# A change to a kernel

A Trainium2 kernel in Tile. Each change is traced through the code before it is run; then its result is given, and at the end why.

## The inputs

From the reference program:

~~~python
D_MODEL = 2048
BATCH = 1
SEQ = 512
DEPTH = 1
D_MIX = D_MODEL
D_RWKV = D_MIX // 2
RWKV_HEAD = 64
RWKV_HEADS = D_RWKV // RWKV_HEAD
D_POOL = D_MIX - D_RWKV
POOL_WINDOWS = (2, 4, 8, 16)
N_POOL_GROUPS = len(POOL_WINDOWS)
POOL_GROUP = D_POOL // N_POOL_GROUPS
DECAY_LORA = max(32, int(round(1.8 * D_RWKV ** 0.5 / 32)) * 32)
AAA_LORA = max(32, int(round(1.8 * D_RWKV ** 0.5 / 32)) * 32)
GATE_LORA = max(32, int(round(0.6 * D_RWKV ** 0.8 / 32)) * 32)
RWKV_SPLITS = (D_RWKV, 2 * D_RWKV, 3 * D_RWKV, 3 * D_RWKV + DECAY_LORA, 3 * D_RWKV + DECAY_LORA + AAA_LORA)
N_RWKV_COLS = 3 * D_RWKV + DECAY_LORA + AAA_LORA + GATE_LORA
D_IN = N_RWKV_COLS + D_POOL
D_FF = ((8 * D_MODEL // 3 + 255) // 256) * 256
CONV_WIDTH = 3
N_MOD = 6
RMS_EPS = 1e-6
GN_EPS = 64e-5
L2_EPS = 1e-12
kernel_name = 'hymba_rwkv7_pool_convffn_adaln'
_drawn_inputs = setup_inputs
def setup_inputs(seed: int = 0) -> dict:
    key = jax.random.key(seed)
    ks = jax.random.split(key, 27)
    L = DEPTH
    def nrm(k, shape, scale):
        return jax.random.normal(k, shape, jnp.float32) * scale
    ratio = jnp.arange(D_RWKV, dtype=jnp.float32) / (D_RWKV - 1)
    w0 = (-7.0 + 5.0 * ratio ** 0.85 + 0.5)[None, :] + nrm(ks[5], (L, D_RWKV), 0.1)
    return {
        'x': nrm(ks[0], (BATCH, SEQ, D_MODEL), 1.0),
        'c': nrm(ks[1], (BATCH, D_MODEL), 1.0),
        'w_ada': nrm(ks[2], (L, D_MODEL, N_MOD * D_MODEL), D_MODEL ** -0.5),
        'b_ada': nrm(ks[3], (L, N_MOD * D_MODEL), 0.01),
        'norm1_g': 1.0 + nrm(ks[4], (L, D_MODEL), 0.05),
        'w_in': nrm(ks[6], (L, D_MODEL, D_IN), D_MODEL ** -0.5),
        'mu_shift': jax.random.uniform(ks[7], (L, N_RWKV_COLS), jnp.float32),
        'w0': w0,
        'w2': nrm(ks[8], (L, DECAY_LORA, D_RWKV), 0.5 * DECAY_LORA ** -0.5),
        'a0': nrm(ks[9], (L, D_RWKV), 0.1),
        'a2': nrm(ks[10], (L, AAA_LORA, D_RWKV), AAA_LORA ** -0.5),
        'g2': nrm(ks[11], (L, GATE_LORA, D_RWKV), GATE_LORA ** -0.5),
        'k_k': 0.85 + nrm(ks[12], (L, D_RWKV), 0.05),
        'k_a': 1.0 + nrm(ks[13], (L, D_RWKV), 0.05),
        'r_k': nrm(ks[14], (L, RWKV_HEADS, RWKV_HEAD), 0.1),
        'ln_x_w': 1.0 + nrm(ks[15], (L, D_RWKV), 0.05),
        'ln_x_b': nrm(ks[16], (L, D_RWKV), 0.01),
        'pool_w': nrm(ks[17], (L, N_POOL_GROUPS, POOL_GROUP, POOL_GROUP), POOL_GROUP ** -0.5),
        'pool_b': nrm(ks[18], (L, N_POOL_GROUPS, POOL_GROUP), 0.01),
        'pool_scale': 1.0 + nrm(ks[19], (L, D_POOL), 0.05),
        'w_out': nrm(ks[20], (L, D_MIX, D_MODEL), D_MIX ** -0.5),
        'norm2_g': 1.0 + nrm(ks[21], (L, D_MODEL), 0.05),
        'w_up': nrm(ks[22], (L, D_MODEL, 2 * D_FF), D_MODEL ** -0.5),
        'conv_w': nrm(ks[23], (L, CONV_WIDTH, 2 * D_FF), CONV_WIDTH ** -0.5),
        'conv_b': nrm(ks[24], (L, 2 * D_FF), 0.01),
        'w_down': nrm(ks[25], (L, D_FF, D_MODEL), D_FF ** -0.5),
        'norm_f_g': 1.0 + nrm(ks[26], (D_MODEL,), 0.05),
    }
def setup_inputs(seed=0):
    import zlib
    import numpy as np
    out = dict(_drawn_inputs(seed))
    spreads = {}
    factors = {'b_ada': 3.512,
     'w2': 2.745,
     'a0': 5.366,
     'ln_x_w': 4.883,
     'ln_x_b': 46.041,
     'pool_b': 8.0,
     'pool_scale': 2.686,
     'conv_b': 8.0}
    for name, (base, spread) in spreads.items():
        noise = np.random.default_rng([zlib.crc32(name.encode()), seed]).standard_normal(out[name].shape)
        drawn = base * np.exp(spread * noise) if base else spread * noise
        out[name] = jnp.asarray(drawn.astype(out[name].dtype))
    for name, factor in factors.items():
        out[name] = (out[name] * factor).astype(out[name].dtype)
    return out
~~~

## The kernel

This version passes the check below. Parts that the changes do not touch are left out, as marked.

~~~python
from contextlib import ExitStack
import numpy as np
import concourse.bass as bass
import concourse.tile as tile
from concourse import mybir
from concourse._compat import with_exitstack
F32 = mybir.dt.float32
F32R = mybir.dt.float32r
BF16 = mybir.dt.bfloat16
AF = mybir.ActivationFunctionType
ALU = mybir.AluOpType
PSUM = bass.MemoryType.PSUM
P = 128
T = 512
D = 2048
KT = D // P
# ... lines 17 to 22 stand in the diff
COLS = {}
_n = 0
for _name, _w in (
    ("b_ada", 96), ("n1", 16), ("n2", 16), ("nf", 16), ("mu", 27), ("w0", 8), ("a0", 8),
    ("kk", 8), ("ka", 8), ("rk", 8), ("lnw", 8), ("lnb", 8), ("pb", 8), ("psc", 8),
    ("cw", 264), ("cb", 88),
):
    COLS[_name] = _n
    _n += _w
NCOL = _n
WIN_ORDER = ["T0", "T1", "T2", "r0", "k0", "v0", "u0", "u1"]
for _p in range(1, NP):
# ... lines 35 to 37 left out
def block_kernel(ctx, tc, a, out, stop=None, dbg=None):
    nc = tc.nc
    V, S, G, PE = nc.vector, nc.scalar, nc.gpsimd, nc.tensor
    cp = ctx.enter_context(tc.tile_pool(name="const", bufs=1))
    actp = ctx.enter_context(tc.tile_pool(name="act", bufs=1))
    wp = ctx.enter_context(tc.tile_pool(name="wts", bufs=2))
    vec = cp.tile([P, NCOL], F32, tag="vec", name="vec")
    nc.sync.dma_start(vec, a["vec"][:, :])
# ... lines 46 to 62 stand in the diff
        return vec[:, COLS[name] + lo : COLS[name] + hi]
    eps = cp.tile([P, 3], F32, tag="eps", name="eps")
    nc.gpsimd.memset(eps[:, 0:1], 1e-6)
    nc.gpsimd.memset(eps[:, 1:2], 64e-5)
    nc.gpsimd.memset(eps[:, 2:3], 0.0)
    drv = cp.tile([P, 27 + 8 + 8], F32, tag="drv", name="drv")
    V.tensor_scalar(drv[:, 0:27], cols("mu", 0, 27), -1.0, 1.0, op0=ALU.mult, op1=ALU.add)
    V.tensor_scalar(drv[:, 27:35], cols("ka", 0, 8), -1.0, 1.0, op0=ALU.mult, op1=ALU.add)
    V.tensor_mul(drv[:, 35:43], cols("pb", 0, 8), cols("psc", 0, 8))
    mod = cp.tile([P, 96], F32, tag="mod", name="mod")
    gsc1 = cp.tile([P, KT], F32, tag="gsc1", name="gsc1")
# ... lines 74 to 91 stand in the diff
        lo = actp.tile([P, T], F32R, tag=f"al{k}", name=f"al{k}")
        V.tensor_tensor(lo, src, hi[:, :].bitcast(F32), op=ALU.subtract)
        return hi, lo
    def rms_scale(pool, pss):
        std = pool.tile([P, T], F32, tag="std", name="std", bufs=1)
        S.activation(std, pss, AF.Sqrt, bias=eps[:, 0:1], scale=1.0 / D)
        rstd = pool.tile([P, T], F32, tag="rstd", name="rstd", bufs=1)
        V.reciprocal(rstd, std)
        return rstd
    mixd = [tc.dram_tile([P, T], F32, name=f"mixd{i}") for i in range(16)]
    first = {}
    p0ctx = ExitStack()
# ... lines 104 to 110 stand in the diff
            xt = p0.tile([P, 2, T], F32, tag=f"x{i}", name=f"x{i}")
            nc.sync.dma_start(xt, a["xT"][:, 2 * i : 2 * i + 2, :])
            xs += [xt[:, 0, :], xt[:, 1, :]]
        with tc.tile_pool(name="ps00", bufs=1, space=PSUM) as ps00:
            pst = ps00.tile([P, T], F32, tag="st", name="pst")
            for k in range(KT):
                sq = p0.tile([P, T], F32, tag="sq", name="sq", bufs=2)
                S.activation(sq, xs[k], AF.Square)
                PE.matmul(pst, ones, sq, start=k == 0, stop=k == KT - 1)
            rstd = rms_scale(p0, pst)
        ps0ctx = ExitStack()
        ps0 = ps0ctx.enter_context(tc.tile_pool(name="ps0", bufs=1, space=PSUM))
        pf = [ps0.tile([P, T], F32, tag=f"pf{i}", name=f"pf{i}") for i in range(8)]
        H = []
        for k in range(KT):
            for part in (1, 0):
                j = part * 16 + k
                wa = p0.tile([P, D], F32, tag="wa", name="wa", bufs=4)
                nc.sync.dma_start(wa, a["ada1"][j, :, :])
                jk = p0.tile([P, D], BF16, tag="jk", name="jk", bufs=1)
                V.scalar_tensor_tensor(jk, wa, 1.0, cb, op0=ALU.mult, op1=ALU.mult,
                                       accum_out=mod[:, j : j + 1])
            V.scalar_tensor_tensor(gsc1[:, k : k + 1], mod[:, 16 + k : 17 + k], b1p[:, k : k + 1],
                                   col("n1", k), op0=ALU.add, op1=ALU.mult)
            V.tensor_add(mod[:, k : k + 1], mod[:, k : k + 1], col("b_ada", k))
            V.tensor_mul(xs[k], xs[k], rstd)
# ... lines 137 to 146 stand in the diff
        if True:
            def shift(ps, m, dst):
                S.activation(dst, ps, AF.Copy, scale=drv[:, m : m + 1])
# ... lines 150 to 156 stand in the diff
            xg1 = ra.tile([P, T], F32, tag="xg1", name="xg1")
            shift(pf[1], 25, xg1)
            S.activation(xg1, xg1, AF.Sigmoid)
# ... lines 160 to 171 stand in the diff
            ps0ctx.close()
    def pool_group(gi):
        win = WINS[gi]
        zs = []
        for i in range(2):
            cur = upad[i]
            lo = 1
# ... lines 179 to 185 stand in the diff
                lo += step
                nb += 1
            z = ring("z")
            V.scalar_tensor_tensor(z, cur[:, 16:], 1.0 / win, upad[i][:, 16:], op0=ALU.mult, op1=ALU.subtract)
            V.tensor_mul(z[:, 0:win], cur[:, 16 : 16 + win], prec[:, 0:win])
# ... lines 191 to 247 stand in the diff
        cs = ra.tile([P, NC, 129], F32, tag="sg", name="cs", bufs=2)
        V.tensor_tensor_scan(cs[:, :, :].rearrange("p c t -> p (c t)"), scanm[:, :, :].rearrange("p c t -> p (c t)"),
                             sg[:, :, :].rearrange("p c t -> p (c t)"), 0.0, op0=ALU.mult, op1=ALU.add)
        mid = ra.tile([P, NC, 1], F32, tag="mid", name="mid", bufs=2)
        V.tensor_copy(mid, cs[:, :, 64:65])
        V.tensor_sub(cs, cs, mid[:, :, :].to_broadcast([P, NC, 129]))
        ep = ra.tile([P, NC, 129], F32, tag="ep", name="ep")
# ... lines 255 to 318 stand in the diff
        for s in range(14, -1, -1):
            n = 15 - s
            pv = prod[:, 0 : n * n].rearrange("p (j t) -> p j t", j=n)
            V.tensor_tensor(
                pv,
                nl[:, s : s + 1, s + 1 : 16].to_broadcast([64, n, n]),
                xyl[:, 1, s + 1 : 16, s + 1 : 16].rearrange("p t j -> p j t"),
                op=ALU.mult,
# ... lines 327 to 404 stand in the diff
                    if c:
                        V.scalar_tensor_tensor(o, pc[HS[h], 256:320], f[HS[h]], sf[HS[h], HS[h]], op0=ALU.mult, op1=ALU.add)
# ... lines 407 to 480 stand in the diff
        if acc is None:
            acc = rb.tile([P, T], F32, tag="acc", name="acc")
            S.activation(acc, src, AF.Square)
        else:
            t = rb.tile([P, T], F32, tag="t0", name="sqx", bufs=2)
            S.activation(t, src, AF.Square)
            V.tensor_add(acc, acc, t)
        return acc
    acc = None
    for fg in range(4):
        pss = [psb() for _ in range(4)]
# ... lines 492 to 510 stand in the diff
    H = []
    for k in range(KT):
        t = rb.tile([P, T], F32, tag="t0", name="h2", bufs=2)
        V.tensor_mul(t, x2[k], rstd)
        S.activation(t, t, AF.Identity, bias=mod[:, 48 + k : 49 + k], scale=gsc2[:, k : k + 1])
        H.append(split_act(k, t))
    if stop == "B":
# ... lines 518 to 529 stand in the diff
        S.activation(y, ps, AF.Identity, bias=col("cb", j), scale=col("cw", 176 + j))
        V.scalar_tensor_tensor(y[:, 1:T], ps[:, 0 : T - 1], col("cw", 88 + j), y[:, 1:T], op0=ALU.mult, op1=ALU.add)
        V.scalar_tensor_tensor(y[:, 2:T], ps[:, 0 : T - 2], col("cw", j), y[:, 2:T], op0=ALU.mult, op1=ALU.add)
        return y
    j0 = 0
    acc = None
    for gi, gn in enumerate(GROUPS):
        A = []
        for jj in range(gn):
            j = j0 + jj
            yv = conv(up_tile(2 * j), j, "t0")
            yg = conv(up_tile(2 * j + 1), 44 + j, "t1")
            S.activation(yg, yg, AF.Silu)
            V.tensor_mul(yv, yv, yg)
            hi = rb.tile([P, T], F32R, tag=f"fh{jj}", name="fh")
            S.copy(hi, yv)
# ... lines 546 to 558 stand in the diff
        j0 += gn
    pst = psb()
    PE.matmul(pst, ones, acc, start=True, stop=True)
    rstd = rms_scale(rb, pst)
    for k in range(KT):
        V.scalar_tensor_tensor(x2[k], x2[k], col("nf", k), rstd, op0=ALU.mult, op1=ALU.mult)
        nc.sync.dma_start(out[:, k, :], x2[k])
def pack(x, c, w_ada, b_ada, norm1_g, w_in, mu_shift, w0, w2, a0, a2, g2, k_k, k_a, r_k, ln_x_w, ln_x_b,
         pool_w, pool_b, pool_scale, w_out, norm2_g, w_up, conv_w, conv_b, w_down, norm_f_g):
    f = np.float32
    A = lambda t: np.asarray(t, f)
    C = np.ascontiguousarray
    o = {}
    def tall(v):
        return A(v).reshape(-1, P).T
    vec = np.zeros((P, NCOL), f)
# ... lines 575 to 577 left out
    put("b_ada", b_ada[0]); put("n1", norm1_g[0]); put("n2", norm2_g[0]); put("nf", norm_f_g)
    mu = np.zeros(27 * P, f)
    mu[: 3360] = A(mu_shift[0])
    put("mu", mu)
    put("w0", w0[0]); put("a0", a0[0]); put("kk", k_k[0]); put("ka", k_a[0]); put("rk", A(r_k[0]).reshape(-1))
    put("lnw", ln_x_w[0]); put("lnb", ln_x_b[0]); put("pb", A(pool_b[0]).reshape(-1)); put("psc", pool_scale[0])
    put("cw", A(conv_w[0]).reshape(-1)); put("cb", conv_b[0])
    o["vec"] = vec
    o["c"] = A(c)
# ... lines 587 to 593 stand in the diff
        for i, n in enumerate("rkv"):
            starts[f"{n}{p}"] = i * 1024 + p * P
        starts[f"u{p}"] = 3360 + p * P
    blk = np.zeros((35, KT, P, P), f)
    for i, n in enumerate(WIN_ORDER):
        w = 32 if n == "T2" else P
        blk[i, :, :, :w] = wi[:, starts[n] : starts[n] + w].reshape(KT, P, w)
    o["win0"] = C(blk[:8].transpose(1, 2, 0, 3)).reshape(KT, P, 8 * P)
    o["win1"] = C(blk[8:].transpose(0, 2, 1, 3)).reshape(27, P, KT * P)
    def ftiles(w):
        k, n = w.shape
        return C(w.reshape(k // P, P, n // P, P).transpose(2, 1, 0, 3)).reshape(n // P, P, k)
    o["wout"] = ftiles(A(w_out[0]))
    wu = A(w_up[0]).reshape(D, 2, NF, P).transpose(0, 2, 1, 3).reshape(D, 88 * P)
    o["wup"] = ftiles(wu)
    o["wdn"] = ftiles(A(w_down[0]))
    lora = np.zeros((NP, P, 3, P), f)
    lora[:, 0:64, 0, :] = A(w2[0]).reshape(64, NP, P).transpose(1, 0, 2)
    lora[:, 64:128, 0, :] = A(a2[0]).reshape(64, NP, P).transpose(1, 0, 2)
    lora[:, :, 1, :] = A(g2[0])[:128].reshape(P, NP, P).transpose(1, 0, 2)
    lora[:, 0:32, 2, :] = A(g2[0])[128:].reshape(32, NP, P).transpose(1, 0, 2)
    o["lora"] = lora
    o["poolw"] = C(A(pool_w[0]).reshape(4, 2, P, 256).transpose(0, 2, 1, 3))
    i = np.arange(P)
    eye = np.eye(P, dtype=f)
    bo = (i[:, None] // 64 == i[None] // 64).astype(f)
    o["cmat"] = C(np.stack([eye, bo, bo / f(64), eye - bo / f(64), np.ones((P, P), f)], 1))
    lt = (i[:, None] < i[None]).astype(f)
    le = (i[:, None] <= i[None]).astype(f)
    o["mask4"] = C(np.stack([lt, le, lt, le], 1))
    ml = np.zeros((P, 2, 64), f)
    tt, ss = (i % 64)[:, None], np.arange(64)[None]
    for n, kb in enumerate((4, 5)):
        ml[:, n] = ((tt >> kb) % 2 == 1) & ((ss >> kb) == (tt >> kb) - 1)
    o["mlev"] = ml
    o["lanei"] = C(np.broadcast_to(np.eye(16, dtype=f), (64, 16, 16)))
    o["prec"] = C(np.broadcast_to(1.0 / np.arange(1, 17, dtype=f), (P, 16)))
    return o
def kernel(**inputs):
    import concourse.bacc as bacc
    from concourse.bass_utils import run_bass_kernel_spmd
    arrays = pack(**inputs)
    nc = bacc.Bacc("TRN2", target_bir_lowering=False, num_devices=1)
    args = {
# ... lines 638 to 640 left out
    out = nc.dram_tensor("out", (P, KT, T), F32, kind="ExternalOutput").ap()
# ... lines 642 to 645 left out
    return np.ascontiguousarray(y.transpose(1, 0, 2).reshape(D, T).T.reshape(1, T, D))
~~~

## The check

Each version is built for the chip and then run in the instruction-level simulator with its race detector on. The run must end, and the outputs must be finite and agree with the reference within bounds. A version can fail by a data race, a semaphore race, a deadlock, NaN or inf, wrong values, a read of memory that it has not written, or a refusal by the build. The simulator fills memory that was never written with NaN and refuses most reads of bytes that still belong to an earlier tile. Tile gives a tile its slot at its first write; tiles of one tag take their slots in the order in which the code first writes them, while other ready work may be reordered; a deadlock over slots is found when the kernel is built. The race detector takes semaphore waits and drains, with what follows from them, as order. Queue order serves between TensorE's matmuls and transposes, except in the row-tile case below; on another engine it does not order a compute instruction's write after an earlier compute instruction's read, whatever the distance. It also counts as data races, when nothing orders them, two engines on one PSUM bank and 32-partition quadrant, reads included; two matmuls from different row tiles of one tiling mode into one bank and quadrant; and two Pool instructions in which different Q7 cores both read or both write the same 16 partitions, the cores being counted from each operand's start partition. A wait on an engine's compute instruction covers its earlier compute instructions. Most reads of SBUF or PSUM bytes last written under another tensor's name are refused, padding included.

## Change 1, to the kernel above

~~~diff
--- before.py
+++ after.py
@@ -17,6 +17,7 @@
 NF = 44
 NP = 8
 NC = 4
+WC = 512
 Q = float(np.exp(-0.5))
 WINS = (2, 4, 8, 16)
 GROUPS = (8, 8, 8, 8, 8, 4)
@@ -46,17 +47,17 @@
     cmat = cp.tile([P, 5, P], F32, tag="cmat", name="cmat")
     nc.sync.dma_start(cmat, a["cmat"][:, :, :])
     ident, bones, bmean, cent, ones = (cmat[:, i, :] for i in range(5))
-    mask4 = cp.tile([P, 4, P], F32, tag="mask4", name="mask4")
-    nc.gpsimd.dma_start(mask4, a["mask4"][:, :, :])
+    masks = cp.tile([P, 4, P], F32, tag="masks", name="masks")
+    nc.sync.dma_start(masks, a["mask4"][:, :, :])
     mlev = cp.tile([P, 2, 64], F32, tag="mlev", name="mlev")
-    nc.gpsimd.dma_start(mlev, a["mlev"][:, :, :])
+    nc.sync.dma_start(mlev, a["mlev"][:, :, :])
     scanm = cp.tile([P, NC, 129], F32, tag="scanm", name="scanm")
     nc.gpsimd.memset(scanm, 1.0)
     nc.gpsimd.memset(scanm[:, :, 0:1], 0.0)
     lanei = cp.tile([64, 16, 16], F32, tag="lanei", name="lanei")
-    nc.gpsimd.dma_start(lanei, a["lanei"][:, :, :])
+    nc.sync.dma_start(lanei, a["lanei"][:, :, :])
     prec = cp.tile([P, 16], F32, tag="prec", name="prec")
-    nc.gpsimd.dma_start(prec, a["prec"][:, :])
+    nc.sync.dma_start(prec, a["prec"][:, :])
     def col(name, i):
         return vec[:, COLS[name] + i : COLS[name] + i + 1]
     def cols(name, lo, hi):
@@ -74,18 +75,26 @@
     gsc2 = cp.tile([P, KT], F32, tag="gsc2", name="gsc2")
     b1p = cp.tile([P, KT], F32, tag="b1p", name="b1p")
     V.tensor_scalar_add(b1p, cols("b_ada", 16, 32), 1.0)
-    def split_weights(src, n):
-        raw = wp.tile([P, 1024], F32, tag="wraw", name="wraw", bufs=3)
-        nc.sync.dma_start(raw[:, :n], src)
-        hi = wp.tile([P, 1024], F32R, tag="whi", name="whi")
-        S.copy(hi[:, :n], raw[:, :n])
-        lo = wp.tile([P, 1024], F32R, tag="wlo", name="wlo")
-        V.tensor_tensor(lo[:, :n], raw[:, :n], hi[:, :n].bitcast(F32), op=ALU.subtract)
+    def split_weights(src):
+        raw = wp.tile([P, WC], F32, tag="wraw", name="wraw", bufs=4)
+        nc.sync.dma_start(raw, src)
+        hi = wp.tile([P, WC], F32R, tag="whi", name="whi", bufs=3)
+        S.copy(hi, raw)
+        lo = wp.tile([P, WC], F32R, tag="wlo", name="wlo", bufs=3)
+        V.tensor_tensor(lo, raw, hi[:, :].bitcast(F32), op=ALU.subtract)
         return hi, lo
     def mm3(ps, wh, wl, xh, xl, start, stop):
         PE.matmul(ps, wh, xh, start=start, stop=False)
         PE.matmul(ps, wh, xl, start=False, stop=False)
         PE.matmul(ps, wl, xh, start=False, stop=stop)
+    def project(ps, src, acts, start=True, stop=True):
+        n = len(acts)
+        for k0 in range(0, n, WC // P):
+            wh, wl = split_weights(src[:, k0 * P : k0 * P + WC])
+            for kk in range(WC // P):
+                k = k0 + kk
+                sl = slice(kk * P, (kk + 1) * P)
+                mm3(ps, wh[:, sl], wl[:, sl], *acts[k], start=start and k == 0, stop=stop and k == n - 1)
     def split_act(k, src):
         hi = actp.tile([P, T], F32R, tag=f"ah{k}", name=f"ah{k}")
         S.copy(hi, src)
@@ -104,7 +113,7 @@
     p0 = p0ctx.enter_context(tc.tile_pool(name="p0", bufs=1))
     if True:
         cb = p0.tile([P, D], F32, tag="cb", name="cb")
-        nc.gpsimd.dma_start(cb, a["c"][0:1, :].partition_broadcast(P))
+        nc.sync.dma_start(cb, a["c"][0:1, :].partition_broadcast(P))
         S.activation(cb, cb, AF.Silu)
         xs = []
         for i in range(8):
@@ -137,10 +146,11 @@
             h = p0.tile([P, T], F32, tag="h", name="h", bufs=2)
             S.activation(h, xs[k], AF.Identity, bias=mod[:, k : k + 1], scale=gsc1[:, k : k + 1])
             H.append(split_act(k, h))
-            wh, wl = split_weights(a["win0"][k, :, :], 1024)
-            for i in range(8):
-                sl = slice(i * P, (i + 1) * P)
-                mm3(pf[i], wh[:, sl], wl[:, sl], *H[k], start=k == 0, stop=k == KT - 1)
+            for i0 in range(0, 8, WC // P):
+                wh, wl = split_weights(a["win0"][k, :, i0 * P : i0 * P + WC])
+                for ii in range(WC // P):
+                    sl = slice(ii * P, (ii + 1) * P)
+                    mm3(pf[i0 + ii], wh[:, sl], wl[:, sl], *H[k], start=k == 0, stop=k == KT - 1)
         p0ctx.close()
         actx = ExitStack()
         ra = actx.enter_context(tc.tile_pool(name="ra", bufs=1))
@@ -150,7 +160,9 @@
                 V.scalar_tensor_tensor(dst[:, 1:T], ps[:, 0 : T - 1], col("mu", m), dst[:, 1:T],
                                        op0=ALU.mult, op1=ALU.add)
             def ring(name):
-                return ra.tile([P, T], F32, tag="ring", name=name, bufs=9)
+                return ring16(name)[:, 16:]
+            def ring16(name):
+                return ra.tile([P, 16 + T], F32, tag="ring", name=name, bufs=7)
             xwa = ra.tile([P, T], F32, tag="xwa", name="xwa")
             shift(pf[0], 24, xwa)
             S.activation(xwa[0:64, :], xwa[0:64, :], AF.Tanh)
@@ -160,12 +172,14 @@
             xg2 = ra.tile([P, T], F32, tag="xg2", name="xg2")
             shift(pf[2], 26, xg2)
             S.activation(xg2, xg2, AF.Sigmoid)
-            rkv = []
+            def vtile(name):
+                return ra.tile([P, T], F32, tag="v", name=name, bufs=2)
+            rkv0 = []
             for i, m in ((3, 0), (4, 8), (5, 16)):
-                t = ring("rkv")
+                t = vtile("v") if i == 5 else ring("rkv")
                 shift(pf[i], m, t)
-                rkv.append(t)
-            upad = [ra.tile([P, 16 + T], F32, tag=f"upad{i}", name=f"upad{i}") for i in range(2)]
+                rkv0.append(t)
+            upad = [ring16("upad") for i in range(2)]
             for i in range(2):
                 nc.gpsimd.memset(upad[i][:, 0:16], 0.0)
                 S.copy(upad[i][:, 16:], pf[6 + i])
@@ -179,7 +193,7 @@
             step = 1
             nb = 0
             while step < win:
-                nxt = ra.tile([P, 16 + T], F32, tag=f"sw{nb % 2}", name="sw")
+                nxt = ring16("sw")
                 V.tensor_add(nxt[:, lo:], cur[:, lo:], cur[:, lo - step : 16 + T - step])
                 cur = nxt
                 step *= 2
@@ -191,57 +205,71 @@
             V.tensor_sub(z[:, 0:win], z[:, 0:win], upad[i][:, 16 : 16 + win])
             zs.append(z)
         pw = ra.tile([P, 2, 256], F32, tag="pw", name="pw")
-        nc.gpsimd.dma_start(pw, a["poolw"][gi, :, :, :])
+        nc.sync.dma_start(pw, a["poolw"][gi, :, :, :])
         for d in range(2):
-            ps = rwtile()
+            ps = atile()
             for i in range(2):
                 PE.matmul(ps, pw[:, i, d * P : (d + 1) * P], zs[i], start=i == 0, stop=i == 1)
             j = gi * 2 + d
             mx = ring("mxp")
             S.activation(mx, ps, AF.Identity, bias=drv[:, 35 + j : 36 + j], scale=col("psc", j))
-            nc.gpsimd.dma_start(mixd[8 + j], mx)
+            nc.sync.dma_start(mixd[8 + j], mx)
     psctx = ExitStack()
     psa = psctx.enter_context(tc.tile_pool(name="psa", bufs=1, space=PSUM))
     def mmtile():
         return psa.tile([P, T], F32, tag="mm", name="mm", bufs=2)
-    def rwtile():
-        return psa.tile([P, T], F32, tag="rw", name="rw", bufs=2)
+    def atile():
+        return psa.tile([P, T], F32, tag="pa", name="pa", bufs=2)
+    def btile():
+        return psa.tile([P, T], F32, tag="pb", name="pb", bufs=2)
+    def ctile(tag):
+        return psa.tile([P, T], F32, tag=tag, name=tag)
     def win_tile(fi):
         ps = mmtile()
-        for half in range(2):
-            wh, wl = split_weights(a["win1"][fi - 8, :, half * 1024 : (half + 1) * 1024], 1024)
-            for kk in range(8):
-                k = half * 8 + kk
-                sl = slice(kk * P, (kk + 1) * P)
-                mm3(ps, wh[:, sl], wl[:, sl], *H[k], start=k == 0, stop=k == KT - 1)
+        project(ps, a["win1"][fi - 8, :, :], H)
         return ps
     sbd = [ra.tile([P, P], F32, tag=f"sbd{i}", name=f"sbd{i}") for i in range(2)]
     for t in sbd:
-        nc.gpsimd.memset(t, 0.0)
+        G.memset(t, 0.0)
+    xy = ra.tile([P, 2, 8, 64], F32, tag="xy", name="xy")
+    G.memset(xy, 0.0)
+    dxz = [tc.dram_tile([32, 2, 32, 32], F32, name=f"dxz{i}") for i in range(2)]
+    for i in range(2):
+        nc.sync.dma_start(dxz[i][:, :, :, :].rearrange("l w i j -> (l w i j)").rearrange("(p n) -> p n", p=P),
+                          xy[:, :, :, 0:32])
     cq = [None]
-    modq = ra.tile([P, 4, 64], F32, tag="modq", name="modq")
-    def ada_rest(n0, n1):
+    modq = ra.tile([P, 4, 16], F32, tag="modq", name="modq")
+    def ada_gate1(n0, n1):
         for n in range(n0, n1):
-            kq, j = divmod(n, 64)
+            kq, j = divmod(n, 16)
             if j == 0:
                 cq[0] = ra.tile([P, T], F32, tag="cq", name="cq")
-                nc.gpsimd.dma_start(cq[0], a["c"][0:1, kq * T : (kq + 1) * T].partition_broadcast(P))
+                nc.sync.dma_start(cq[0], a["c"][0:1, kq * T : (kq + 1) * T].partition_broadcast(P))
                 S.activation(cq[0], cq[0], AF.Silu)
-            wa = ra.tile([P, T], F32, tag="war", name="war", bufs=3)
-            nc.gpsimd.dma_start(wa, a["ada2"][kq, j, :, :])
+            wa = ra.tile([P, T], F32, tag="war", name="war", bufs=2)
+            nc.sync.dma_start(wa, a["ada2"][kq, j, :, :])
             jk = ra.tile([P, T], BF16, tag="jkr", name="jkr")
             V.scalar_tensor_tensor(jk, wa, 1.0, cq[0], op0=ALU.mult, op1=ALU.mult,
                                    accum_out=modq[:, kq, j : j + 1])
-    def pair(p, rkv):
+    HS = (slice(0, 64), slice(64, 128))
+    BS = tuple(slice(32 * b, 32 * b + 32) for b in range(4))
+    def ch(t):
+        return t[:, :].rearrange("p (c t) -> p c t", c=NC)
+    def r8(t, n=64):
+        return t[:, 0 : 8 * n].rearrange("p (s j) -> p s j", s=8)
+    class Pair:
+        pass
+    def stage_a(p, rkv):
+        q = Pair()
         r, k, v = rkv
-        lw = ra.tile([P, 3, P], F32, tag="lw", name="lw", bufs=2)
-        nc.gpsimd.dma_start(lw, a["lora"][p, :, :, :])
-        psw = rwtile()
+        lw = q.lw = ra.tile([P, 3, P], F32, tag="lw", name="lw", bufs=2)
+        nc.sync.dma_start(lw, a["lora"][p, :, :, :])
+        psw = atile()
         PE.matmul(psw, lw[0:64, 0, :], xwa[0:64, :], start=True, stop=True)
         sg = ra.tile([P, NC, 129], F32, tag="sg", name="sg", bufs=2)
-        nc.gpsimd.memset(sg[:, :, 0:1], 0.0)
-        S.activation(sg[:, :, 1:129], psw[:, :].rearrange("p (c t) -> p c t", c=NC), AF.Sigmoid, bias=col("w0", p))
-        psal = rwtile()
+        G.memset(sg[:, :, 0:1], 0.0)
+        S.activation(sg[:, :, 1:129], ch(psw), AF.Sigmoid, bias=col("w0", p))
+        psal = atile()
         PE.matmul(psal, lw[64:128, 0, :], xwa[64:128, :], start=True, stop=True)
         al = ring("al")
         S.activation(al, psal, AF.Sigmoid, bias=col("a0", p))
@@ -255,64 +283,38 @@
         S.activation(ep, cs, AF.Exp, scale=-Q)
         em = ra.tile([P, NC, 129], F32, tag="em", name="em")
         S.activation(em, cs, AF.Exp, scale=Q)
-        fdec = ra.tile([P, NC - 1, 1], F32, tag="fdec", name="fdec", bufs=2)
+        fdec = q.fdec = ra.tile([P, NC - 1, 1], F32, tag="fdec", name="fdec", bufs=2)
         V.tensor_mul(fdec, ep[:, 0 : NC - 1, 128:129], em[:, 1:NC, 0:1])
-        def ch(t):
-            return t[:, :].rearrange("p (c t) -> p c t", c=NC)
         sq = ring("sq")
         S.activation(sq, k, AF.Square, scale=col("kk", p))
-        psn = rwtile()
+        psn = atile()
         PE.matmul(psn, bones, sq, start=True, stop=True)
         inv = ring("inv")
         V.tensor_scalar_max(inv, psn, 1e-24)
         S.activation(inv, inv, AF.Ln)
         S.activation(inv, inv, AF.Exp, scale=-0.5)
-        kk = ring("kkn")
-        V.scalar_tensor_tensor(kk, k, col("kk", p), inv, op0=ALU.mult, op1=ALU.mult)
-        k2 = ring("k2")
-        S.activation(k2, al, AF.Identity, bias=drv[:, 27 + p : 28 + p], scale=col("ka", p))
-        V.tensor_mul(k2, k2, k)
-        ar = ra.tile([P, NC, 2, P], F32, tag="ar", name="ar")
-        V.scalar_tensor_tensor(ar[:, :, 0, :], ch(kk), -1.0, ep[:, :, 0:128], op0=ALU.mult, op1=ALU.mult)
-        V.tensor_mul(ar[:, :, 1, :], ch(r), ep[:, :, 1:129])
-        bt = ring("bt")
-        V.tensor_mul(bt, kk, al)
+        V.scalar_tensor_tensor(inv, k, col("kk", p), inv, op0=ALU.mult, op1=ALU.mult)
+        ar = q.ar = ra.tile([P, NC, 2, P], F32, tag="ar", name="ar", bufs=2)
+        V.scalar_tensor_tensor(ar[:, :, 0, :], ch(inv), -1.0, ep[:, :, 0:128], op0=ALU.mult, op1=ALU.mult)
+        bt = q.bt = ra.tile([P, T], F32, tag="bt", name="bt", bufs=2)
+        V.tensor_mul(bt, inv, al)
         V.tensor_mul(ch(bt), ch(bt), em[:, :, 1:129])
-        kt = ring("kt")
-        V.tensor_mul(ch(kt), ch(k2), em[:, :, 1:129])
-        rk = ring("rk")
-        V.scalar_tensor_tensor(rk, r, col("rk", p), k2, op0=ALU.mult, op1=ALU.mult)
-        psb = rwtile()
-        PE.matmul(psb, bones, rk, start=True, stop=True)
-        bv = ra.tile([P, T], F32, tag="bv", name="bv")
-        V.tensor_mul(bv, psb, v)
-        tok = []
-        for nm, src in (("vT", v), ("bT", bt), ("kT", kt)):
-            pst = rwtile()
-            for c in range(NC):
-                PE.transpose(pst[:, c * P : (c + 1) * P], src[:, c * P : (c + 1) * P], ident)
-            t = ra.tile([P, NC, P], F32, tag=nm, name=nm)
-            S.copy(t, pst[:, :].rearrange("p (c t) -> p c t", c=NC))
-            tok.append(t)
-        vT, bT, kT = tok
-        nt = ra.tile([P, 8, P], F32, tag="nt", name="nt")
-        L = []
-        for c in range(NC):
-            lc = ra.tile([P, 2, 3, P], F32, tag=f"L{c}", name=f"L{c}")
-            for h in range(2):
-                hs = slice(64 * h, 64 * h + 64)
-                ps = psa.tile([P, 4, P], F32, tag="sys", name="sys", bufs=2)
-                PE.matmul(ps[:, 0:2, :], bt[hs, c * P : (c + 1) * P], ar[hs, c, :, :], start=True, stop=True)
-                PE.matmul(ps[:, 2:4, :], kt[hs, c * P : (c + 1) * P], ar[hs, c, :, :], start=True, stop=True)
-                V.tensor_mul(nt[:, 2 * c + h, :], ps[:, 0, :], mask4[:, 0, :])
-                V.tensor_mul(lc[:, h, :, :], ps[:, 1:4, :], mask4[:, 1:4, :])
-            L.append(lc)
-        dn = tc.dram_tile([8, 16, 8, 16], F32, name=f"dn{p}")
-        for b in range(8):
-            nc.gpsimd.dma_start(dn[b, :, :, :], nt[16 * b : 16 * b + 16, :, 16 * b : 16 * b + 16])
+        nt = q.nt = ra.tile([P, 8, P], F32, tag="nt", name="nt", bufs=2)
+        for g in range(2):
+            ps = atile()
+            for i in range(4):
+                c, h = 2 * g + i // 2, i % 2
+                PE.matmul(ps[:, i * P : (i + 1) * P], bt[HS[h], c * P : (c + 1) * P], ar[HS[h], c, 0, :],
+                          start=True, stop=True)
+            V.tensor_mul(nt[:, 4 * g : 4 * g + 4, :], ps[:, :].rearrange("p (s t) -> p s t", s=4),
+                         masks[:, 0:1, :].to_broadcast([P, 4, P]))
+        dn = tc.dram_tile([32, 32, 32], F32, name=f"dn{p}")
+        for b in range(4):
+            nc.sync.dma_start(dn[8 * b : 8 * b + 8, :, :].rearrange("s i j -> i s j"), nt[BS[b], :, BS[b]])
         nl = ra.tile([64, 16, 16], F32, tag="nl", name="nl")
-        for b in range(8):
-            nc.gpsimd.dma_start(nl[8 * b : 8 * b + 8, :, :], dn[b, :, :, :].rearrange("i s j -> s i j"))
+        for e in range(2):
+            es = slice(16 * e, 16 * e + 16)
+            nc.sync.dma_start(nl[32 * e : 32 * e + 32, :, :], dn[0:32, es, es])
         xyl = ra.tile([64, 2, 16, 16], F32, tag="xyl", name="xyl")
         V.tensor_copy(xyl[:, 1, :, :], lanei)
         prod = ra.tile([64, 256], F32, tag="prod", name="prod")
@@ -327,78 +329,120 @@
             )
             V.tensor_reduce(xyl[:, 1, s, s + 1 : 16], pv, axis=mybir.AxisListType.X, op=ALU.add)
         V.tensor_copy(xyl[:, 0, :, :], xyl[:, 1, :, :].rearrange("p i j -> p j i"))
-        dx = tc.dram_tile([64, 2, 16, 16], F32, name=f"dx{p}")
-        nc.gpsimd.dma_start(dx, xyl)
-        xy = ra.tile([P, 2, 8, 64], F32, tag="xy", name="xy")
-        nc.gpsimd.memset(xy, 0.0)
-        for b in range(8):
+        dx = dxz[p % 2]
+        for e in range(2):
+            es = slice(16 * e, 16 * e + 16)
             for w in range(2):
-                o = 16 * (b % 4)
-                nc.gpsimd.dma_start(xy[16 * b : 16 * b + 16, w, :, o : o + 16],
-                                    dx[8 * b : 8 * b + 8, w, :, :].rearrange("s i j -> i s j"))
+                nc.sync.dma_start(dx[:, w, es, es], xyl[32 * e : 32 * e + 32, w, :, :])
+        x4 = q.x4 = ra.tile([P, 8, 2, 32], F32, tag="x4", name="x4")
+        for b in range(4):
+            nc.sync.dma_start(x4[BS[b], :, :, :], dx[8 * b : 8 * b + 8, :, :, :].rearrange("s w i j -> i s w j"))
+        V.tensor_mul(ar[:, :, 1, :], ch(r), ep[:, :, 1:129])
+        k2 = ring("k2")
+        S.activation(k2, al, AF.Identity, bias=drv[:, 27 + p : 28 + p], scale=col("ka", p))
+        V.tensor_mul(k2, k2, k)
+        kt = q.kt = ra.tile([P, T], F32, tag="kt", name="kt", bufs=2)
+        V.tensor_mul(ch(kt), ch(k2), em[:, :, 1:129])
+        V.scalar_tensor_tensor(k2, r, col("rk", p), k2, op0=ALU.mult, op1=ALU.mult)
+        psb = atile()
+        PE.matmul(psb, bones, k2, start=True, stop=True)
+        bv = q.bv = ra.tile([P, T], F32, tag="bv", name="bv", bufs=2)
+        V.tensor_mul(bv, psb, v)
+        q.v = v
+        return q
+    def stage_b(p, q):
+        nt, x4 = q.nt, q.x4
+        X, Y = x4[:, :, 0, :], x4[:, :, 1, :]
+        pT = btile()
+        for s in range(8):
+            for b in range(4):
+                PE.matmul(pT[BS[b], s * 32 : s * 32 + 32], nt[BS[b], s, BS[b]], X[BS[b], s, :], start=True, stop=True,
+                          tile_position=(32 * b, 32 * b))
+        Tm = ra.tile([P, 8, 32], F32, tag="Tm", name="Tm4")
+        V.tensor_mul(Tm, r8(pT, 32), mlev[:, 0:1, 0:32].to_broadcast([P, 8, 32]))
+        pX = btile()
+        for w in range(2):
+            for s in range(8):
+                o = 256 * w + s * 32
+                for b in range(4):
+                    l, r_ = (Y, Tm) if w == 0 else (Tm, Y)
+                    PE.matmul(pX[BS[b], o : o + 32], l[BS[b], s, :], r_[BS[b], s, :], start=True, stop=True,
+                              tile_position=(32 * b, 32 * b))
+        for b in range(4):
+            o = 32 * (b % 2)
+            V.tensor_add(xy[BS[b], :, :, o : o + 32], x4[BS[b]].rearrange("p s w j -> p w s j"),
+                         pX[BS[b], :].rearrange("p (w s j) -> p w s j", w=2, s=8))
         X, Y = xy[:, 0, :, :], xy[:, 1, :, :]
-        y2 = ra.tile([P, 8, 64], F32, tag="y2", name="y2")
-        HS = (slice(0, 64), slice(64, 128))
-        def r8(t):
-            return t[:, :].rearrange("p (s j) -> p s j", s=8)
-        for lev in range(2):
-            pT = rwtile()
-            for s in range(8):
-                for h in range(2):
-                    PE.matmul(pT[HS[h], s * 64 : s * 64 + 64], nt[HS[h], s, HS[h]], X[HS[h], s, :], start=True, stop=True)
-            Tm = ra.tile([P, 8, 64], F32, tag="Tm", name="Tm")
-            V.tensor_mul(Tm, r8(pT), mlev[:, lev : lev + 1, :].to_broadcast([P, 8, 64]))
-            pX = rwtile()
-            for s in range(8):
-                for h in range(2):
-                    PE.matmul(pX[HS[h], s * 64 : s * 64 + 64], Y[HS[h], s, :], Tm[HS[h], s, :], start=True, stop=True)
-            pY = rwtile()
-            for s in range(8):
-                for h in range(2):
-                    PE.matmul(pY[HS[h], s * 64 : s * 64 + 64], Tm[HS[h], s, :], Y[HS[h], s, :], start=True, stop=True)
-            V.tensor_add(X, X, r8(pX))
-            if lev == 0:
-                V.tensor_add(Y, Y, r8(pY))
-            else:
-                V.tensor_add(Y[0:64], Y[0:64], r8(pY)[0:64])
-                V.tensor_add(y2[64:128], Y[64:128], r8(pY)[64:128])
-        pT = rwtile()
+        pT = btile()
         for s in range(8):
-            PE.matmul(pT[64:128, s * 64 : s * 64 + 64], nt[0:64, s, 64:128], X[0:64, s, :], start=True, stop=True)
+            for h in range(2):
+                PE.matmul(pT[HS[h], s * 64 : s * 64 + 64], nt[HS[h], s, HS[h]], X[HS[h], s, :], start=True, stop=True)
+        Tm = ra.tile([P, 8, 64], F32, tag="Tm", name="Tm")
+        V.tensor_mul(Tm, r8(pT), mlev[:, 1:2, :].to_broadcast([P, 8, 64]))
+        pX = btile()
+        for s in range(8):
+            PE.matmul(pX[0:64, s * 64 : s * 64 + 64], Y[0:64, s, :], Tm[0:64, s, :], start=True, stop=True)
+        pY = btile()
+        for s in range(8):
+            for h in range(2):
+                PE.matmul(pY[HS[h], s * 64 : s * 64 + 64], Tm[HS[h], s, :], Y[HS[h], s, :], start=True, stop=True)
+        x5 = ra.tile([64, 8, 64], F32, tag="x5", name="x5")
+        V.tensor_add(x5, X[0:64], r8(pX)[0:64])
+        y1 = q.y1 = ra.tile([64, 8, 64], F32, tag="y1", name="y1")
+        y2 = q.y2 = ra.tile([P, 8, 64], F32, tag="y2", name="y2")
+        V.tensor_add(y2[64:128], Y[64:128], r8(pY)[64:128])
+        V.tensor_add(y1, Y[0:64], r8(pY)[0:64])
+        pT = btile()
+        for s in range(8):
+            PE.matmul(pT[64:128, s * 64 : s * 64 + 64], nt[0:64, s, 64:128], x5[:, s, :], start=True, stop=True)
         Tm = ra.tile([P, 8, 64], F32, tag="Tm", name="Tm6")
         S.copy(Tm[64:128], r8(pT)[64:128])
-        pY = rwtile()
+        pY = btile()
         for s in range(8):
             PE.matmul(pY[0:64, s * 64 : s * 64 + 64], Tm[64:128, s, :], y2[64:128, s, :], start=True, stop=True)
         S.copy(y2[0:64], r8(pY)[0:64])
-        py = psa.tile([P, T], F32, tag="y", name="py")
+    def stage_c(p, q):
+        ar, bt, kt, v, y1, y2 = q.ar, q.bt, q.kt, q.v, q.y1, q.y2
+        py = ctile("y")
         st = None
         for c in range(NC):
-            pc = psa.tile([P, T], F32, tag="ch", name="pc")
+            cl = slice(c * P, (c + 1) * P)
+            pst = btile()
+            for i, src in enumerate((v, bt, kt)):
+                PE.transpose(pst[:, i * P : (i + 1) * P], src[:, cl], ident)
+            tok = ra.tile([P, 3, P], F32, tag="tok", name="tok", bufs=2)
+            S.copy(tok, pst[:, 0 : 3 * P].rearrange("p (i t) -> p i t", i=3))
+            lc = ra.tile([P, 2, 3, P], F32, tag="L", name="L", bufs=2)
+            for h in range(2):
+                ps = btile()
+                PE.matmul(ps[:, 0:128], bt[HS[h], cl], ar[HS[h], c, 1, :], start=True, stop=True)
+                PE.matmul(ps[:, 128:384], kt[HS[h], cl], ar[HS[h], c, :, :], start=True, stop=True)
+                V.tensor_mul(lc[:, h, :, :], ps[:, 0:384].rearrange("p (i t) -> p i t", i=3), masks[:, 1:4, :])
+            pc = ctile("ch")
             for m in range(2):
                 ms = slice(64 * m, 64 * m + 64)
                 if c:
                     PE.matmul(pc[ms, 0:128], ar[:, c, 0, ms], st, start=True, stop=False)
                 for h in range(2):
-                    o = pc[ms, 64 * h : 64 * h + 64]
-                    PE.matmul(o, L[c][:, h, 1, ms], vT[:, c, HS[h]], start=c == 0, stop=c == 0 or h == 1)
+                    PE.matmul(pc[ms, 64 * h : 64 * h + 64], lc[:, h, 1, ms], tok[:, 0, HS[h]], start=c == 0,
+                              stop=c == 0 or h == 1)
             R = ra.tile([P, P], F32, tag="R", name="R", bufs=2)
             S.copy(R, pc[:, 0:128])
             for h in range(2):
                 s = 2 * c + h
-                PE.matmul(pc[0:64, 128 + 64 * h : 192 + 64 * h], Y[0:64, s, :], R[0:64, HS[h]], start=True, stop=True)
+                PE.matmul(pc[0:64, 128 + 64 * h : 192 + 64 * h], y1[:, s, :], R[0:64, HS[h]], start=True, stop=True)
                 PE.matmul(pc[64:128, 128 + 64 * h : 192 + 64 * h], y2[:, s, :], R[:, HS[h]], start=True, stop=True)
             U = ra.tile([P, P], F32, tag="U", name="U", bufs=2)
             V.tensor_copy(U, pc[:, 128:256])
             if c < NC - 1:
                 for h in range(2):
                     o = pc[HS[h], 256:320]
-                    PE.matmul(o, kT[:, c, HS[h]], vT[:, c, HS[h]], start=True, stop=False)
-                    PE.matmul(o, bT[:, c, HS[h]], U[:, HS[h]], start=False, stop=True)
+                    PE.matmul(o, tok[:, 2, HS[h]], tok[:, 0, HS[h]], start=True, stop=False)
+                    PE.matmul(o, tok[:, 1, HS[h]], U[:, HS[h]], start=False, stop=True)
                 sn = sbd[c % 2]
-                f = fdec[:, c, :]
+                f = q.fdec[:, c, :]
                 if c:
-                    sf = ra.tile([P, P], F32, tag="sf", name="sf", bufs=2)
+                    sf = ra.tile([P, P], F32, tag="sf", name="sf")
                     S.activation(sf, st, AF.Copy, scale=f)
                 for h in range(2):
                     o = sn[HS[h], HS[h]]
@@ -407,74 +451,104 @@
                     else:
                         V.tensor_scalar_mul(o, pc[HS[h], 256:320], f[HS[h]])
             for h in range(2):
-                o = py[HS[h], c * P : (c + 1) * P]
+                o = py[HS[h], cl]
                 if c:
                     PE.matmul(o, st[HS[h], HS[h]], ar[HS[h], c, 1, :], start=True, stop=False)
-                PE.matmul(o, vT[:, c, HS[h]], L[c][:, h, 2, :], start=c == 0, stop=False)
-                PE.matmul(o, U[:, HS[h]], L[c][:, h, 0, :], start=False, stop=True)
+                PE.matmul(o, tok[:, 0, HS[h]], lc[:, h, 2, :], start=c == 0, stop=False)
+                PE.matmul(o, U[:, HS[h]], lc[:, h, 0, :], start=False, stop=True)
             if c < NC - 1:
                 st = sn
-        y = ring("y")
+        y = ra.tile([P, T], F32, tag="post", name="y", bufs=2)
         S.copy(y, py)
-        pyc = rwtile()
+        pyc = ctile("y")
         PE.matmul(pyc, cent, y, start=True, stop=True)
-        sq = ring("sqy")
+        sq = ra.tile([P, T], F32, tag="post", name="sqy", bufs=2)
         S.activation(sq, pyc, AF.Square)
-        pv = rwtile()
+        pv = ctile("ch")
         PE.matmul(pv, bmean, sq, start=True, stop=True)
-        rs = ring("rs")
+        rs = ra.tile([P, T], F32, tag="post", name="rs", bufs=2)
         S.activation(rs, pv, AF.Ln, bias=eps[:, 1:2])
         S.activation(rs, rs, AF.Exp, scale=-0.5)
         V.tensor_mul(rs, pyc, rs)
         S.activation(rs, rs, AF.Identity, bias=col("lnb", p), scale=col("lnw", p))
-        V.tensor_add(rs, rs, bv)
-        pg = rwtile()
-        PE.matmul(pg, lw[:, 1, :], xg1, start=True, stop=False)
-        PE.matmul(pg, lw[0:32, 2, :], xg2[0:32, :], start=False, stop=True)
+        V.tensor_add(rs, rs, q.bv)
+        pg = ctile("ch")
+        PE.matmul(pg, q.lw[:, 1, :], xg1, start=True, stop=False)
+        PE.matmul(pg, q.lw[0:32, 2, :], xg2[0:32, :], start=False, stop=True)
         V.tensor_mul(rs, rs, pg)
-        nc.gpsimd.dma_start(mixd[p], rs)
-    fi = 8
-    for p in range(NP):
+        nc.sync.dma_start(mixd[p], rs)
+    sp = {}
+    def win_pair(p):
+        for i in range(3):
+            ps = win_tile(8 + 3 * (p - 1) + i)
+            t = ra.tile([P, T], F32, tag="spill", name="spill", bufs=2)
+            shift(ps, 8 * i + p, t)
+            d = tc.dram_tile([P, T], F32, name=f"sp{p}_{i}")
+            nc.sync.dma_start(d, t)
+            sp[p, i] = d
+    def start_pair(p):
         if p:
             rkv = []
             for i in range(3):
-                ps = win_tile(fi)
-                fi += 1
-                t = ring("rkv")
-                shift(ps, 8 * i + p, t)
+                t = vtile("v") if i == 2 else ring("rkv")
+                nc.sync.dma_start(t, sp[p, i])
                 rkv.append(t)
-        pair(p, rkv)
-        ada_rest(32 * p, 32 * p + 32)
-        if p == 0:
-            pool_group(0)
+        else:
+            rkv = rkv0
+        return stage_a(p, rkv)
+    def hp():
+        return tc.high_priority(offset=100000)
+    pool_group(0)
+    with hp():
+        q = start_pair(0)
+        stage_b(0, q)
+    win_pair(1)
+    for p in range(NP):
+        if p + 1 < NP:
+            if p + 2 < NP:
+                win_pair(p + 2)
+            with hp():
+                qn = start_pair(p + 1)
+        with hp():
+            stage_c(p, q)
+            if p + 1 < NP:
+                stage_b(p + 1, qn)
+                q = qn
+        ada_gate1(8 * p, 8 * p + 8)
     for gi in range(1, 4):
         upad = []
         for i in range(2):
-            ps = win_tile(fi)
-            fi += 1
-            u = ra.tile([P, 16 + T], F32, tag=f"upad{i}", name=f"upad{i}")
-            nc.gpsimd.memset(u[:, 0:16], 0.0)
+            ps = win_tile(29 + 2 * (gi - 1) + i)
+            u = ring16("upad")
+            G.memset(u[:, 0:16], 0.0)
             S.copy(u[:, 16:], ps)
             upad.append(u)
         pool_group(gi)
     V.tensor_add(modq[:, 0, :], modq[:, 0, :], modq[:, 1, :])
     V.tensor_add(modq[:, 2, :], modq[:, 2, :], modq[:, 3, :])
     V.tensor_add(modq[:, 0, :], modq[:, 0, :], modq[:, 2, :])
-    V.tensor_add(mod[:, 32:96], modq[:, 0, :], cols("b_ada", 32, 96))
-    V.scalar_tensor_tensor(gsc2, mod[:, 64:80], 1.0, cols("n2", 0, 16), op0=ALU.add, op1=ALU.mult)
+    V.tensor_add(mod[:, 32:48], modq[:, 0, :], cols("b_ada", 32, 48))
     psctx.close()
     actx.close()
     if stop == "A":
         return
     rb = ctx.enter_context(tc.tile_pool(name="rb", bufs=1))
     psm = ctx.enter_context(tc.tile_pool(name="psm", bufs=8, space=PSUM))
+    cb2 = rb.tile([P, D], F32, tag="cb2", name="cb2")
+    nc.sync.dma_start(cb2, a["c"][0:1, :].partition_broadcast(P))
+    S.activation(cb2, cb2, AF.Silu)
+    def ada(j):
+        wa = rb.tile([P, D], F32, tag="wa2", name="wa2", bufs=2)
+        nc.sync.dma_start(wa, a["ada3"][j - 48, :, :])
+        jk = rb.tile([P, D], BF16, tag="jk2", name="jk2")
+        V.scalar_tensor_tensor(jk, wa, 1.0, cb2, op0=ALU.mult, op1=ALU.mult, accum_out=mod[:, j : j + 1])
     def psb():
         return psm.tile([P, T], F32, tag="b", name="b")
     korder = list(range(8, 16)) + list(range(8))
     M = {}
     for k in korder:
         t = rb.tile([P, T], F32, tag="t0", name="mxl", bufs=2)
-        nc.gpsimd.dma_start(t, mixd[k])
+        nc.sync.dma_start(t, mixd[k])
         M[k] = split_act(k, t)
     x2 = []
     def sumsq(acc, src):
@@ -492,19 +566,20 @@
         for half in (1, 0):
             for i in range(4):
                 f = fg * 4 + i
-                wh, wl = split_weights(a["wout"][f, :, half * 1024 : (half + 1) * 1024], 1024)
-                for kk in range(8):
-                    k = half * 8 + kk
-                    sl = slice(kk * P, (kk + 1) * P)
-                    mm3(pss[i], wh[:, sl], wl[:, sl], *M[k], start=k == 8, stop=k == 7)
+                project(pss[i], a["wout"][f, :, half * 1024 : (half + 1) * 1024],
+                        [M[half * 8 + kk] for kk in range(8)], start=half == 1, stop=half == 0)
+            for j in range(4):
+                ada(48 + fg * 8 + (1 - half) * 4 + j)
         for i in range(4):
             f = fg * 4 + i
             xt = rb.tile([P, T], F32, tag="t1", name="xr", bufs=2)
-            nc.gpsimd.dma_start(xt, a["xT"][:, f, :])
+            nc.sync.dma_start(xt, a["xT"][:, f, :])
             t = rb.tile([P, T], F32, tag=f"x2_{f}", name=f"x2_{f}")
             V.scalar_tensor_tensor(t, pss[i], mod[:, 32 + f : 33 + f], xt, op0=ALU.mult, op1=ALU.add)
             x2.append(t)
             acc = sumsq(acc, t)
+    V.tensor_add(mod[:, 48:80], mod[:, 48:80], cols("b_ada", 48, 80))
+    V.scalar_tensor_tensor(gsc2, mod[:, 64:80], 1.0, cols("n2", 0, 16), op0=ALU.add, op1=ALU.mult)
     pst = psb()
     PE.matmul(pst, ones, acc, start=True, stop=True)
     rstd = rms_scale(rb, pst)
@@ -518,12 +593,7 @@
         return
     def up_tile(n):
         ps = psb()
-        for half in range(2):
-            wh, wl = split_weights(a["wup"][n, :, half * 1024 : (half + 1) * 1024], 1024)
-            for kk in range(8):
-                k = half * 8 + kk
-                sl = slice(kk * P, (kk + 1) * P)
-                mm3(ps, wh[:, sl], wl[:, sl], *H[k], start=k == 0, stop=k == KT - 1)
+        project(ps, a["wup"][n, :, :], H)
         return ps
     def conv(ps, j, tag):
         y = rb.tile([P, T], F32, tag=tag, name=tag, bufs=2)
@@ -546,13 +616,15 @@
             lo = rb.tile([P, T], F32R, tag=f"fl{jj}", name="fl")
             V.tensor_tensor(lo, yv, hi[:, :].bitcast(F32), op=ALU.subtract)
             A.append((hi, lo))
+            if gi == 0:
+                ada(80 + 2 * jj)
+                ada(81 + 2 * jj)
+                if jj == gn - 1:
+                    V.tensor_add(mod[:, 80:96], mod[:, 80:96], cols("b_ada", 80, 96))
         last = gi == len(GROUPS) - 1
         for f in range(16):
             ps = psb()
-            wh, wl = split_weights(a["wdn"][f, :, j0 * P : (j0 + gn) * P], gn * P)
-            for jj in range(gn):
-                sl = slice(jj * P, (jj + 1) * P)
-                mm3(ps, wh[:, sl], wl[:, sl], *A[jj], start=jj == 0, stop=jj == gn - 1)
+            project(ps, a["wdn"][f, :, j0 * P : (j0 + gn) * P], A)
             V.scalar_tensor_tensor(x2[f], ps, mod[:, 80 + f : 81 + f], x2[f], op0=ALU.mult, op1=ALU.add)
             if last:
                 acc = sumsq(acc, x2[f])
@@ -587,7 +659,8 @@
     o["xT"] = C(A(x)[0].T.reshape(KT, P, T).transpose(1, 0, 2))
     wa = A(w_ada[0]).T.reshape(96, P, D)
     o["ada1"] = C(wa[:32])
-    o["ada2"] = C(wa[32:].reshape(64, P, 4, T).transpose(2, 0, 1, 3))
+    o["ada2"] = C(wa[32:48].reshape(16, P, 4, T).transpose(2, 0, 1, 3))
+    o["ada3"] = C(wa[48:])
     wi = A(w_in[0])
     starts = {"T0": 3072, "T1": 3200, "T2": 3328}
     for p in range(NP):
~~~

### Trace

**1. Hunks in order.**
- WC=512. `mask4` becomes `masks`; the constant loads and `cb` move to the sync queue.
- `split_weights` uses 512-wide tiles: wraw bufs 4, whi and wlo bufs 3. `project` is new, and the first phase loads in two halves.
- Ring tiles become 528 wide, bufs 7; `upad` and `sw` join the ring. `vtile` is new.
- PSUM tags: mm 2, pa 2, pb 2, y 1, ch 1.
- `xy` and two DRAM tiles `dxz` are zeroed once. `ada_gate1` covers 16 blocks; later ones go to `ada`.
- `pair` splits into `stage_a`, `stage_b` and `stage_c`. The system matmuls are regrouped and a 32-wide level is added.
- `win_pair` spills to DRAM, and `hp` sets priorities.
- The later phase uses `project`, `cb2`, `ada` and `ada3`.

**2. Weight chunks.** `for k0 in range(0, n, WC // P)` with n=16 gives k0 = 0, 4, 8, 12. Start falls on k=0 and stop on k=15. With n=8 there are two trips, and the last group (gn=4) has one trip of exactly 512 columns. For `wout`, half 1 runs first with start and half 0 ends with stop, matching the earlier k==8 and k==7. In the first phase pf[0..3] and pf[4..7] each get the right slice of 1024 columns. The arithmetic stands.

**3. PSUM banks.** 2+2+2+1+1 = 8 banks. In `stage_c`, `pyc` takes tag y after `S.copy(y, py)`; `pv` takes ch after the last `pc`; `pg` takes ch after both readings of `pv` into `rs`. None of these needs something that is written only after it.

**4. SBUF while `ra` is open.** Const about 11,488 bytes, act 65,536, wts 10×2048 = 20,480: together 97,504. For `ra`:
- xwa, xg1, xg2: 6,144; ring 7×2112 = 14,784; v 4,096; pw 2,048; sbd 1,024; xy 4,096; cq, modq, war, jkr 7,424: sum 39,616.
- lw 3,072; sg 4,160; mid 64; ep, em 4,160; fdec 64; ar 8,192; bt 4,096; nt 8,192: sum 71,616.
- nl, xyl, prod 4,096; x4 2,048; kt, bv 8,192; Tm, x5, y1, y2 8,192; tok 3,072; L 6,144; R, U, sf 2,560; post 4,096; spill 4,096: sum 114,112.

The total is 211,616 against about 208 KiB. It fits with about 1,200 bytes left. The later phase has rb at about 106 KiB, and with the 95 KiB above it sits near 201 KiB.

**5. Slots over the pairs.** The ring holds r, k and two `upad` when `pool_group(0)` begins. Its `sw` and `z` make 6, the second `sw` makes 7, and the first `sw` is free once the first `z` is finished, so the second `z` has a slot from the free pool. In `stage_a`, r, k, al, sq, inv and k2 are 6 tiles. For `v` (bufs 2): v of pair p+1 is written while v of pair p is live, and v of p+2 comes in code after `stage_c(p)`. `x4` (bufs 1) is read by `stage_b(p+1)` before `stage_a(p+2)` writes it. `y1` and `y2` of p+1 come after `stage_c(p)`. No slot cycle appears.

**6. The DRAM inverse.** `dn` is indexed 8b+s; `nl[32*e + l]` takes the 16-blocks e=0 and 1. `dxz` is zeroed once and later writes touch only `[es, es]`, so off-diagonal blocks stay zero. For p=2 the tile of p=0 is reused with the same blocks. `xy` gets o = 32*(b%2); its other blocks keep the memset's zeros because `stage_b` no longer updates X and Y in place. Each read there has a written source: `x5`, `y1`, and both halves of `y2`.

**7. The 32-wide matmuls.** `tile_position=(32 * b, 32 * b)` with outputs at `pT[BS[b], ...]`. Do four row tiles share a bank and quadrant? They share the bank, but row tile b writes only quadrant b. The two-way level is alike: row tile 64h writes partitions 64h to 64h+63. `pT[64:128]` uses row tile 0 alone; the last `pY[0:64]` uses row tile 64 alone.

**8. The regrouped system matmuls in `stage_a`.** The removed code took a fresh `sys` tile for each h. The new code is:
`ps = atile()`, then `for i in range(4): c, h = 2 * g + i // 2, i % 2`, with `PE.matmul(ps[:, i * P : (i + 1) * P], bt[HS[h], ...], ar[HS[h], c, 0, :], start=True, stop=True)`.
With g=0:
- i=0: c=0, h=0, operand partitions 0-63, row tile 0, output partitions 0-127, columns 0-127.
- i=1: c=0, h=1, operand partitions 64-127, row tile 64, output partitions 0-127, columns 128-255.
- i=2: c=1, row tile 0, columns 256-383. i=3: row tile 64, columns 384-511.

The tile is 512 fp32, one 2 KiB bank. So row tiles 0 and 64 of one mode (K=64, M=128) write one bank in all four quadrants. g=1 repeats this, as does every pair.

**9. Does anything order i=0 before i=1?** Nothing stands between them: `bt` and `ar[:, :, 0, :]` are ready before i=0, and the only reader of `ps`, `V.tensor_mul(nt[...])`, follows all four. The Trainium skill's PSUM page says different row tiles may not access one PSUM bank at once, that software must synchronise them, and that such writes measured as collisions or wrong sums. Tile gives two TensorE instructions queue order only, which does not serve across row tiles. Disjoint columns do not help, as the rule is by bank and quadrant. This is a data race, certain on every schedule.

**10. Does `stage_c` repeat it?** There `ps = btile()` stands inside `for h in range(2)`, so each bank sees one row tile. In `py`, st with K=64 at h writes only the partitions of HS[h]. `pg` mixes K=128 and K=32, which are different modes. `pc` has `y1` with K=64 in row tile 0 only. These are clean.

**11. Other places.** `ada` writes mod columns 48 to 95 before their bias adds; `gsc2` comes after columns 64-79. The zeroing DMA pairs a 2-D view of 128×512 with a 4-D source of 128×2×8×32: the counts match, and how the builder takes the differing ranks is not in the printed lines.

**12. Weighing.** Build, space and slots appear to hold, and the arithmetic is consistent. The first fault to be met should be in `stage_a(0)`, where the matmuls of h=0 and h=1 go unordered into one `pa` bank. The race detector is expected to report it.

Verdict before the run: it fails with a data race (chance of passing: 4 in 100).

### Result

The version failed with a data race.

~~~text
PsumBankConflict: PSUM bank conflict (core 0): PE WRITE(pa_1157) and the earlier PE WRITE(pa_1157) both use PSUM bank 1, partitions 0-31, and nothing orders them: the earlier instruction is PE instruction #458 and engine PE is only synchronized with PE instructions through #430. PSUM collision: two Tensor Engine matmuls from different row tiles (stationary operands at SBUF partitions 0 and 64, tiling mode 64x128) write the same PSUM bank quadrant (partitions 0-127 and 0-127) without ordering. The PE array runs different row tiles of one tiling mode concurrently; on trn2 this is NRT error 1004 (PSUM_COLLISION) at 4 or more fp32 columns per matmul and silently wrong sums at 1-2 columns.
Prior Instruction I-1158 :  PE Matmult wait:S[DVE_49]>=172 out=[dt.float32@pa_1157_set:[[512, 128], [1, 128]]] in=[dt.float32@ar_1151_set:[[1024, 64], [1, 128]], dt.float32@bt_1153_set:[[512, 64], [1, 128]]] start_tensor_calc=True stop_tensor_calc=True tile_size=(64, 128) tile_position=(0, 0) 
Current Instruction I-1159 :  PE Matmult out=[dt.float32@pa_1157_set+128:[[512, 128], [1, 128]]] in=[dt.float32@ar_1151_set+65536:[[1024, 64], [1, 128]], dt.float32@bt_1153_set+32768:[[512, 64], [1, 128]]] start_tensor_calc=True stop_tensor_calc=True tile_size=(64, 128) tile_position=(64, 0) 
~~~

## Trying a fix

Steps 8 and 9 found it: I-1158 and I-1159 are h=0 and h=1 of one `pa_1157`, positions (0, 0) and (64, 0), tile size (64, 128), bank 1. Each bank needs one row tile, so the tiles are regrouped by head. Other printed tiles follow this rule.

~~~diff
--- before.py
+++ after.py
@@ -301,11 +301,11 @@
         V.tensor_mul(ch(bt), ch(bt), em[:, :, 1:129])
         nt = q.nt = ra.tile([P, 8, P], F32, tag="nt", name="nt", bufs=2)
-        for g in range(2):
+        nth = nt[:, :, :].rearrange("p (c h) t -> p c h t", h=2)
+        for h in range(2):
             ps = atile()
-            for i in range(4):
-                c, h = 2 * g + i // 2, i % 2
-                PE.matmul(ps[:, i * P : (i + 1) * P], bt[HS[h], c * P : (c + 1) * P], ar[HS[h], c, 0, :],
+            for c in range(NC):
+                PE.matmul(ps[:, c * P : (c + 1) * P], bt[HS[h], c * P : (c + 1) * P], ar[HS[h], c, 0, :],
                           start=True, stop=True)
-            V.tensor_mul(nt[:, 4 * g : 4 * g + 4, :], ps[:, :].rearrange("p (s t) -> p s t", s=4),
+            V.tensor_mul(nth[:, :, h, :], ps[:, :].rearrange("p (s t) -> p s t", s=4),
                          masks[:, 0:1, :].to_broadcast([P, 4, P]))
         dn = tc.dram_tile([32, 32, 32], F32, name=f"dn{p}")
@@ -698,5 +698,5 @@
     tt, ss = (i % 64)[:, None], np.arange(64)[None]
     for n, kb in enumerate((4, 5)):
-        ml[:, n] = ((tt >> kb) % 2 == 1) & ((ss >> kb) == (tt >> kb) - 1)
+        ml[:, n] = ((tt >> kb) % 2 == 1) & ((ss >> kb) == 0)
     o["mlev"] = ml
     o["lanei"] = C(np.broadcast_to(np.eye(16, dtype=f), (64, 16, 16)))
~~~

Each `pa` bank now sees one row tile, and `nt` keeps slot 2c+h through a strided write. The race hid a second fault, mended too: `mlev[:, 0:1, 0:32]` was all zero for odd 32-blocks, since their 16-level mask sat in columns 32 to 47. Level 1 keeps its mask. Space and bank counts are unchanged. The main risks are the strided view and any further fault the early stop hid. Chance of passing: 80 in 100.

The patched version passed the check.

The run confirms the patch in the simulator; the patched version was not run on a chip. It cures the race and adds no ordering instruction. No run tested the `mlev` edit alone. "Each bank needs one row tile" and "Other printed tiles follow this rule" are too wide: `stage_b` puts four row tiles into one bank, in separate quadrants. "Each `pa` bank now sees one row tile" holds per tile: banks are reused.

## Why change 1 failed

The Trainium skill's PSUM page gives the rule: different row tiles of one tiling mode may not write one bank and quadrant at the same time, and software must order them. Disjoint columns do not help. The earlier kernel had the same operand split, but its `sys` tile was allocated inside the h loop, so each tile took writes from one row tile.

The fault would show on a chip too: the page gives error 1004 at four or more columns, and these matmuls have 128.

The code holds a second fault, found by reading; no run showed it. A mask read through a 32-wide slice has to count its columns inside the 32-block, while the old line counted them inside the 64-block. With `(ss >> kb) == 0`, level 0 has ones in columns 0-15 for the upper half of every 32-block, and level 1 is unchanged.

The trace in hindsight. Steps 8 and 9 decided it, and they hold.

Step 3 is false in "both readings of `pv` into `rs`": `pv` is read once, by the Ln activation.

Step 10's "each bank sees one row tile" holds for each tile, not for each bank: three `pb` tiles a chunk share two slots, so over the chunks a bank takes both row tiles. The read that empties a tile before its slot is reused orders them, so the step's conclusion stands.

Step 12 is false in "the arithmetic is consistent". The change reads `mlev` level 0 as `mlev[:, 0:1, 0:32]`, but `pack` uses `i % 64`. For partitions 48-63 and 112-127, `tt >> 4` is 3, which puts the ones in columns 32-47; within columns 0-31 the mask is zero where ones are needed in 0-15. Wrong values were likely, but no run had the race mended and this line left. No step examined `mlev`.

Step 4's bytes recount to 211,616. Step 11's doubt about the zeroing DMA's ranks is settled: the patched version has that DMA and passed.

To carry over. When matmuls are regrouped to share a PSUM tile, list the start partition of each stationary operand, and do not let two row tiles of one tiling mode write one bank and quadrant unless something orders them. When a mask is then read through a narrower slice, check its entries against the new block size.
